# A change to a kernel

A Trainium2 kernel in raw Bass. Each change is traced through the code before it is run; then its result is given, and at the end why.

## The inputs

From the reference program:

~~~python
D_MODEL = 1024
BATCH = 1
SEQ = 1024
DEPTH = 2
DEC_BATCH = 8
DEC_SEQ = 8
PAST_LEN = 256
PAGE_SIZE = 128
N_A = DEPTH // 2
N_B = DEPTH - N_A
RET_HEADS = 8
RET_DK = D_MODEL // RET_HEADS
RET_DV = 2 * RET_DK
RET_QK_W = RET_HEADS * RET_DK
RET_V_W = RET_HEADS * RET_DV
RET_IN_W = 2 * RET_QK_W + 2 * RET_V_W
RET_CHUNK = 128
ROPE_BASE = 10000.0
SB_HEADS = 16
SB_DH = D_MODEL // SB_HEADS
SB_W = SB_HEADS * SB_DH
SB_IN_W = 2 * SB_W
SB_QBLOCK = 128
SB_BIAS_INIT = -6.0
EPS = 1e-6
kernel_name = "yoco_retention_stickbreaking_step"
F32 = jnp.float32
_drawn_inputs = setup_inputs
def setup_inputs(seed: int = 0) -> dict:
    key = jax.random.key(seed)
    ks = jax.random.split(key, 24)
    n_pages = PAST_LEN // PAGE_SIZE
    n_used = DEC_BATCH * n_pages
    n_pool = n_used + max(n_used // 4, 1)
    nrm = jax.random.normal
    page_table = jax.random.permutation(ks[0], n_pool)[:n_used].reshape(DEC_BATCH, n_pages).astype(jnp.int32)
    return {
        "x_prompt": nrm(ks[1], (BATCH, SEQ, D_MODEL), F32),
        "x_sample": nrm(ks[2], (DEC_BATCH, DEC_SEQ, D_MODEL), F32),
        "state_ret": 0.1 * nrm(ks[3], (N_A, DEC_BATCH, RET_HEADS, RET_DK, RET_DV), F32),
        "cache_k": nrm(ks[4], (n_pool, PAGE_SIZE, SB_HEADS, SB_DH), F32),
        "cache_v": nrm(ks[5], (n_pool, PAGE_SIZE, SB_HEADS, SB_DH), F32),
        "page_table": page_table,
        "c_prompt": nrm(ks[6], (BATCH, D_MODEL), F32),
        "c_sample": nrm(ks[7], (DEC_BATCH, D_MODEL), F32),
        "ada_w": nrm(ks[8], (DEPTH, D_MODEL, 3 * D_MODEL), F32) * D_MODEL ** -0.5,
        "ada_b": 0.01 * nrm(ks[9], (DEPTH, 3 * D_MODEL), F32),
        "norm_g": 1.0 + 0.05 * nrm(ks[10], (DEPTH, D_MODEL), F32),
        "ret_w_in": nrm(ks[11], (N_A, D_MODEL, RET_IN_W), F32) * D_MODEL ** -0.5,
        "ret_norm_g": 1.0 + 0.05 * nrm(ks[12], (N_A, RET_V_W), F32),
        "ret_w_out": nrm(ks[13], (N_A, RET_V_W, D_MODEL), F32) * RET_V_W ** -0.5,
        "kv_norm_g": 1.0 + 0.05 * nrm(ks[14], (D_MODEL,), F32),
        "w_kv": nrm(ks[15], (D_MODEL, 2 * SB_W), F32) * D_MODEL ** -0.5,
        "sb_q_g": 1.0 + 0.05 * nrm(ks[16], (N_B, SB_DH), F32),
        "sb_k_g": 1.0 + 0.05 * nrm(ks[17], (SB_DH,), F32),
        "sb_w_in": nrm(ks[18], (N_B, D_MODEL, SB_IN_W), F32) * D_MODEL ** -0.5,
        "sb_w_out": nrm(ks[19], (N_B, SB_W, D_MODEL), F32) * SB_W ** -0.5,
        "sb_bias": SB_BIAS_INIT + 0.5 * nrm(ks[20], (N_B, SB_HEADS), F32),
    }
def setup_inputs(seed=0):
    import zlib
    import numpy as np
    out = dict(_drawn_inputs(seed))
    spreads = {}
    factors = {'ret_norm_g': 2.675, 'sb_q_g': 42.999, 'sb_bias': 5.026}
    for name, (base, spread) in spreads.items():
        noise = np.random.default_rng([zlib.crc32(name.encode()), seed]).standard_normal(out[name].shape)
        drawn = base * np.exp(spread * noise) if base else spread * noise
        out[name] = __import__('jax').numpy.asarray(drawn.astype(out[name].dtype))
    for name, factor in factors.items():
        out[name] = (out[name] * factor).astype(out[name].dtype)
    return out
~~~

## The kernel

This version passes the check below. Parts that the changes do not touch are left out, as marked.

~~~python
import math
from contextlib import ExitStack
import concourse.bass as bass
from concourse import mybir
from concourse.alu_op_type import AluOpType as ALU
ACT = mybir.ActivationFunctionType
AX = mybir.AxisListType
F32 = mybir.dt.float32
F32R = mybir.dt.float32r
I32 = mybir.dt.int32
P = 128
D = 1024
KD = D // P
SEQ = 1024
NPT = SEQ // P
NT = NPT + 1
DB, DS = 8, 8
# ... lines 18 to 23 left out
DK, DV = 128, 256
AH = 16
DH = 64
NB = 512
EPS = 1e-6
FAR = -2.0 ** 30
def semaphores(nc, ctx, *prefixes):
    made = []
    def named(prefix):
        def sem(name):
            made.append(nc.alloc_semaphore(f"{prefix}_{name}"))
            return made[-1]
# ... lines 36 to 58 left out
def build_program(nc, t_in, t_out):
    ctx = ExitStack()
    with ctx:
        persist = Persistent(nc, ctx, t_in)
        banks = ExitStack()
        at = nc.sbuf_base
        with ExitStack() as joined:
            hw_sem, rt_sem, ro_sem, kq_sem = semaphores(nc, joined, "hw", "rt", "ro", "kq")
            with ExitStack() as layer:
# ... lines 68 to 70 left out
                block = joined.enter_context(nc.Block(no_gpsimd_drain=True))
                first = FirstWeights(nc, "ro", t_in["ret_w_out"][0], H * DV // P)
                ahead = RetainedAhead(nc, at, banks.enter_context(nc.psum_tensor("rt_acc", [P, 2, NB], F32)), first)
                kept = retention_heads(nc, t_in, t_out, persist, h, head, first, ahead, block, rt_sem)
            late = ExitStack()
            late_sem = semaphores(nc, late, "pa")
            with ExitStack() as middle:
                pairs = PairBuffers(nc)
# ... lines 79 to 85 stand in the diff
        first = FirstWeights(nc, "ao", t_in["sb_w_out"][0], KD)
        sa = SampleBuffers(nc, proj.kept)
        held = Held(nc, sa, pairs, ctx.enter_context(nc.psum_tensor("z", [P, 2, NB], F32)))
        attention(nc, t_in, t_out, persist, proj, first, sa, held, pairs, kq_stored, late, late_sem)
        output(nc, t_in, t_out, persist, first, sa, held)
class Persistent:
    def __init__(self, nc, ctx, t_in):
        def sb(name, shape, dt=F32):
            return ctx.enter_context(nc.sbuf_tensor(name, shape, dt))
# ... lines 95 to 98 left out
        self.gate = sb("gate", [NC, 2, D])
        self.parts = nc.alloc_sbuf_tensor_at("kq_parts", [P, 2, NB // P, P], F32R, offset=gate_at)
        self.cond_t = sb("cond_t", [P, KD, NC])
        self.norm_g = sb("norm_g", [P, KD])
        self.ret_g = sb("ret_g", [P, 2 * KD])
        self.k_gain = sb("k_gain", [P, DH])
        self.q_gain = sb("q_gain", [P, DH])
# ... lines 106 to 113 stand in the diff
        self.attended = nc.dram_tensor("attended", (D, NT * P), F32, kind="Internal").ap()
class Modulated:
    def __init__(self, nc, ctx):
        self.hi = ctx.enter_context(nc.sbuf_tensor("rt_h_hi", [P, KD, SEQ + 2 * NS], F32R))
        self.lo, self.raw = overlaid(nc, ctx, "rt_h_lo", "rt_h_raw", [P, KD, SEQ])
        self.raw_s = ctx.enter_context(nc.sbuf_tensor("rt_h_raw_s", [P, KD, NS], F32))
class HeadWeights:
    QKV = 2 * DK + DV
    def __init__(self, nc, loaded):
        QKV = self.QKV
        self.loaded = loaded
        self.at = at = at_top(nc, 2 * KD * (QKV + DV) * 4)
        self.g_hi = nc.alloc_sbuf_tensor_at("rt_g_hi", [P, KD, DV], F32R, offset=at)
        self.g_lo = nc.alloc_sbuf_tensor_at("rt_g_lo", [P, KD, DV], F32R, offset=at + KD * DV * 4)
        self.g_raw = nc.alloc_sbuf_tensor_at("rt_g_raw", [P, KD, DV], F32, offset=at + KD * DV * 4)
        at += 2 * KD * DV * 4
        self.w_hi = nc.alloc_sbuf_tensor_at("rt_w_hi", [P, KD, QKV], F32R, offset=at)
# ... lines 131 to 137 left out
def opening(nc, t_in, ps, h, head):
    ctx = ExitStack()
    with ctx:
        def sb(name, shape, dt=F32):
            return ctx.enter_context(nc.sbuf_tensor(f"op_{name}", shape, dt))
        sem = semaphores(nc, ctx, "op")
# ... lines 144 to 161 left out
        def bank(name, n=1):
            return ctx.enter_context(nc.psum_tensor(f"op_{name}", [P, n, NB], F32))
# ... lines 164 to 172 left out
        block = ctx.enter_context(nc.Block(no_gpsimd_drain=True))
        @block.sync
        def _(sp):
# ... lines 176 to 187 left out
        def _(pool):
# ... lines 189 to 198 left out
            for l in range(2):
                pool.dma_start(ps.gate[:, l, :], t_in["ada_b"][l:l + 1, 2 * D:3 * D].to_broadcast([NC, D])).then_inc(bias_loaded, 16)
            pool.dma_start(ps.k_gain[:], t_in["sb_k_g"].rearrange("(o n) -> o n", o=1).to_broadcast([P, DH])).then_inc(bias_loaded, 16)
            pool.dma_start(ps.q_gain[:], t_in["sb_q_g"].to_broadcast([P, DH])).then_inc(bias_loaded, 16)
# ... lines 203 to 207 left out
        def _(act):
# ... lines 209 to 221 left out
        def _(pe):
# ... lines 223 to 255 left out
        def _(dve):
# ... lines 257 to 303 left out
def tile_preparation(nc, ps, sem, sets, x, xn, full, squares, small, tr, proj, xn_free, h_free):
    ss, root, rstd = small[:, 0], small[:, 1], small[:, 2]
    squared, rooted, inverted, scaled = sem("x_squared"), sem("x_rooted"), sem("x_inverted"), sem("x_scaled")
    turned, sample_scaled, full_ready = sem("turned_x"), sem("sample_scaled"), sem("full_ready")
    h_hi_s, h_lo_s = sem("h_hi_s"), sem("h_lo_s")
    EARLY = proj.EARLY
# ... lines 310 to 314 left out
    def act_slot(act, n, s):
# ... lines 316 to 333 left out
        if here(n, t):
            q = order(n, t)
            act.wait_ge(full_ready, q + 1)
            h_free(act, n, t)
            nc.scalar.copy(proj.hi(t), full[:, q % 2, :, 0:rows(t)]).then_inc(h_hi_s, 1)
    def pe_slot(pe, n, s):
        t = s - 1
        if here(n, t):
            r, q = rows(t), order(n, t)
            pe.wait_ge(scaled, q + 1)
            if q >= 2:
                pe.wait_ge(full_ready, q - 1)
# ... lines 346 to 379 left out
def product(nc, dst, h_hi, h_lo, w_hi, w_lo, t, before=None):
# ... lines 381 to 395 left out
        self.stored, self.gates_loaded, self.first_lo = stored, gates_loaded, first_lo
# ... lines 397 to 415 left out
def retention_heads(nc, t_in, t_out, ps, h_in, w_of, first, ahead, block, sem):
    ctx = ExitStack()
    with ctx:
        def sb(name, shape, dt=F32):
            return ctx.enter_context(nc.sbuf_tensor(f"rt_{name}", shape, dt))
# ... lines 421 to 463 left out
        def bank(name, n=1):
            return ctx.enter_context(nc.psum_tensor(f"rt_{name}", [P, n, NB], F32))
        acc, acc_g = ahead.acc, bank("acc_g", 2)
        tr, sc, out, st = bank("tr"), bank("sc"), bank("out"), bank("st")
        consts = sem("consts")
# ... lines 469 to 474 left out
        rooted, inverted, rated, stored, cleared = sem("rooted"), sem("inverted"), sem("rated"), sem("stored"), sem("cleared")
        o_turned, o_out, last_stored = sem("o_turned"), sem("o_out"), sem("last_stored")
# ... lines 477 to 479 left out
        gates_stored, gates_loaded = sem("gates_stored"), sem("gates_loaded")
# ... lines 481 to 491 left out
        GATES = 5
        G_PARTS = [(0, 0), (0, 1), (1, 0), None, (1, 1), (2, 0), (2, 1), (3, 0), (3, 1)]
# ... lines 494 to 505 left out
        def _(sp):
# ... lines 507 to 543 left out
        def _(pool):
# ... lines 545 to 571 left out
        def _(pe):
# ... lines 573 to 629 left out
            def gates(i, ks):
# ... lines 631 to 668 left out
            def head(h, first=False):
# ... lines 670 to 691 left out
                for t in range(NT):
# ... lines 693 to 696 left out
                    else:
                        i, half = G_PARTS[t]
# ... lines 699 to 721 left out
        def _(act):
# ... lines 723 to 726 left out
            def take(h, t):
                r, kind = rows(t), 0 if t < NPT else 1
# ... lines 729 to 839 left out
        def _(dve):
# ... lines 841 to 866 left out
            def split_samples():
                dve.wait_ge(sample_hi, 1)
                nc.vector.tensor_tensor(h_hi[:, :, SEQ + NS:], h_raw_s[:], h_hi[:, :, SEQ:SEQ + NS].bitcast(F32), ALU.subtract).then_inc(h_lo_s, 1)
# ... lines 870 to 873 left out
            def gate_part(h):
                dve.wait_ge(gate_made, h + 2)
                for c in range(4):
                    gate = ps.gate[:, 0, c * DV:(c + 1) * DV]
# ... lines 878 to 911 left out
            def update(h, t):
# ... lines 913 to 922 left out
                else:
                    join(h)
                    dve.wait_ge(new_free, h + 1)
                    for n, src in enumerate((acc[:, 0], acc[:, 1], st[:, 0], tr[:, 0])):
                        pair = slice(2 * n, 2 * n + 2)
# ... lines 928 to 938 left out
            def split_w(h, q):
                dve.wait_ge(w_hi_s, h * 4 + (q + 1))
                part = slice(2 * q, 2 * q + 2)
                nc.vector.tensor_tensor(w_lo[:, part, :], w_raw[:, part, :], w_hi[:, part, :].bitcast(F32),
                                        ALU.subtract).then_inc(w_lo_s, 1)
            def split_g(h, q):
                dve.wait_ge(g_hi_s, h * 2 + (q + 1))
                part = slice(4 * q, 4 * q + 4)
                nc.vector.tensor_tensor(g_lo[:, part, :], g_raw[:, part, :], g_hi[:, part, :].bitcast(F32),
                                        ALU.subtract).then_inc(g_lo_s, 1)
# ... lines 949 to 977 left out
            def rest_ahead():
                dve.wait_ge(ahead_hi, 1)
                lo, hi, own = ahead.a_lo[:, 1], ahead.a_hi[:, 1], ahead.own
                nc.vector.tensor_tensor(lo[:, 0:own, :], ahead.a_raw[:, 1, 0:own, :], hi[:, 0:own, :].bitcast(F32), ALU.subtract)
                nc.vector.tensor_tensor(lo[:, own:, :], o_t[:, :, P:2 * P], hi[:, own:, :].bitcast(F32), ALU.subtract)
            def head(h, last, opens=False):
# ... lines 984 to 1026 left out
                if last:
                    take_turned(h, 4)
                    for k in range(first.KT):
                        dve.wait_ge(first_hi, k + 1)
                        dve.wait_ge(first_made, k + 1)
                        nc.vector.tensor_tensor(first.lo[:, k, :], first.raw[:, k, :], ahead.w_hi[:, k, :].bitcast(F32),
                                                ALU.subtract).then_inc(first_lo, 1)
# ... lines 1034 to 1039 left out
            dve.wait_ge(consts, 80)
# ... lines 1041 to 1053 left out
class SampleBuffers:
# ... lines 1055 to 1059 left out
    def __init__(self, nc, at):
# ... lines 1061 to 1076 left out
        self.k_t = sb("k_t", [P, 2, HP, NK])
# ... lines 1078 to 1080 left out
        self.o_own = sb("o_own", [P, 2, GR, DH])
# ... lines 1082 to 1087 left out
    def load_page(self, sp, t_in, cache, dst, entry, signal):
        page = sp.value_load(self.pages[0:1, bass.ds(entry, 1)], min_val=0, max_val=t_in[cache].shape[0] - 1)
        sp.dma_start(dst, t_in[cache][bass.ds(page, 1)].rearrange("o s h d -> (o s) (h d)")).then_inc(signal, 16)
class PairBuffers:
    def __init__(self, nc):
        self.at = at = -(-nc.sbuf_base // 32) * 32
        def sb(name, shape, dt=F32):
            nonlocal at
# ... lines 1096 to 1101 stand in the diff
        self.g_t = sb("g_t", [P, 2, SEQ])
        self.far_below = sb("far_below", [P, P])
        self.far_r = sb("far_r", [P, P], F32R)
# ... lines 1105 to 1109 left out
        self.queries_at = at
        self.q_lo = sb("q_lo0", [P, 2, SEQ], F32R)
        self.g_out = sb("g_out", [P, 2, NB])
# ... lines 1113 to 1125 stand in the diff
    def __init__(self, nc, sa, pairs, z):
        self.z = z
        self.at = pairs.at
        self.w_hi = nc.alloc_sbuf_tensor_at("ao_w_hi0", [P, KD, NB], F32R, offset=pairs.at)
        assert pairs.gates_at >= pairs.at + KD * NB * 4
        assert DB * sa.HP * sa.GW >= 2 * D
        self.gate_p = nc.alloc_sbuf_tensor_at("ao_gate_p", [P, D], F32, offset=sa.q_diag_at)
        self.gate_s = nc.alloc_sbuf_tensor_at("ao_gate_s", [NS, D], F32, offset=sa.q_diag_at + D * 4)
        self.scaled = nc.alloc_sbuf_tensor_at("ao_scaled", [P, 2, NB], F32, offset=pairs.gates_at)
        at = pairs.gates_at + SEQ * 4
        self.own_raw = nc.alloc_sbuf_tensor_at("ao_own_raw", [P, SEQ], F32, offset=at)
        self.own_lo = nc.alloc_sbuf_tensor_at("ao_own_lo", [P, SEQ], F32R, offset=at)
        self.a_hi = nc.alloc_sbuf_tensor_at("ao_a_hi", [P, NPT, KD, P], F32R, offset=pairs.queries_at)
        at = pairs.queries_at + KD * SEQ * 4
# ... lines 1140 to 1143 left out
        self.lo = nc.alloc_sbuf_tensor_at("ao_a_lo1", shape, F32R, offset=sa.freed)
    def hi(self, t):
        return self.a_hi[:, (t - self.FIRST - 1) % NPT]
def attention(nc, t_in, t_out, ps, proj, first, sa, held, pairs, kq_stored, ctx, sem):
    with ctx:
        def sb(name, shape, dt=F32):
            return ctx.enter_context(nc.sbuf_tensor(f"pa_{name}", shape, dt))
        PAIRS = AH // 2
        UNITS = PAIRS * NPT
        def where(u):
            pair, i = u // NPT, u % NPT
# ... lines 1155 to 1181 left out
        sb("pairs", [P, (pairs.end - pairs.at) // 4])
# ... lines 1183 to 1188 left out
        k_t = [pairs.k_t, sb("k_t1", [P, 2, SEQ], F32R)]
        q_hi = [pairs.q_hi, sb("q_hi1", [P, 2, SEQ], F32R)]
        q_lo = [pairs.q_lo, sb("q_lo1", [P, 2, SEQ], F32R)]
# ... lines 1192 to 1195 left out
        def bank(name, n=1):
            return ctx.enter_context(nc.psum_tensor(f"pa_{name}", [P, n, NB], F32))
# ... lines 1198 to 1201 left out
        stored = [sem("stored0"), sem("stored1")]
# ... lines 1203 to 1219 left out
        block = ctx.enter_context(nc.Block(no_gpsimd_drain=True))
# ... lines 1221 to 1258 left out
        def kq_landed(engine):
            for n, count in enumerate(KQ_STORES):
                engine.wait_ge(kq_stored[n], 16 * count)
        v_rows = t_out["v_prompt"][0].rearrange("(t p) h d -> p t (h d)", p=P)
        @block.sync
        def _(sp):
            def load_pair(pair):
                if pair >= 2:
                    sp.wait_ge(scored, ends[NPT * (pair - 1) - 1] + 1)
                load_heads(sp, ps, pair, k_t[pair % 2], q_hi[pair % 2], q_lo[pair % 2], heads_loaded[pair % 2])
            def load_v(pair):
                if pair >= 2:
                    sp.wait_ge(attended, sums_done(ends[NPT * (pair - 1) - 1]))
                src = v_rows[:, :, pair * 2 * DH:(pair + 1) * 2 * DH]
                sp.dma_start(v2[:, pair % 2], src).then_inc(loaded["v"][pair % 2], 16)
            def load_g(pair):
                if pair >= 2:
                    sp.wait_ge(stored[pair % 2], 16 * (pair // 2))
# ... lines 1277 to 1279 left out
                sp.dma_start(g_t[:, pair % 2, :], ps.g_cols[pair * P:(pair + 1) * P, 0:SEQ]).then_inc(loaded["g"][pair % 2], 16)
# ... lines 1281 to 1311 left out
            turned_at = {max(p for p in page_slots if page_slots[p][0] == b) + 1: b for b in range(DB)}
# ... lines 1313 to 1336 left out
            for n in range(2):
                sp.wait_ge(stored[n], 16 * len(range(n, PAIRS - 1, 2)))
# ... lines 1339 to 1344 left out
        def _(pool):
            def store_gates(t):
                pool.wait_ge(g_ready, t + 1)
                half = ps.g_cols[NB:2 * NB, :]
# ... lines 1349 to 1354 left out
            def store(pair):
                pool.wait_ge(gated, pair + 1)
# ... lines 1357 to 1369 left out
        def _(pe):
# ... lines 1371 to 1393 left out
            def score(p):
# ... lines 1395 to 1408 left out
                pair, t = where(at.u)
# ... lines 1410 to 1433 left out
            def attend(p):
# ... lines 1435 to 1443 left out
                pair, t = where(at.u)
# ... lines 1445 to 1536 left out
            for k in range(KD):
                pe.wait_ge(wo_lo_s, k + 1)
                lo = held.lo[:, 1, k, :] if k < held.LOADED else held.own_lo[:, t * P:(t + 1) * P]
# ... lines 1540 to 1543 left out
        def _(act):
# ... lines 1545 to 1631 left out
        def _(dve):
# ... lines 1633 to 1703 left out
            def gate(u):
                pair, t = where(u)
# ... lines 1706 to 1755 left out
            def rest_a(t):
                dve.wait_ge(a_hi_s, t - held.FIRST)
                cols, hi = slice(t * P, (t + 1) * P), held.hi(t)
# ... lines 1759 to 1773 left out
def retained_out(nc, t_in, ps, first, x, rated, proj, ahead, kept, block, sem):
    ctx = ExitStack()
    with ctx:
        def sb(name, shape, dt=F32):
            return ctx.enter_context(nc.sbuf_tensor(f"ro_{name}", shape, dt))
# ... lines 1779 to 1804 left out
        normed, turned, full_ready, h_hi_s, h_lo_s = sem("normed"), sem("turned"), sem("full_ready"), sem("h_hi_s"), sem("h_lo_s")
# ... lines 1806 to 1808 left out
        EARLY = proj.EARLY
# ... lines 1810 to 1818 left out
        def _(sp):
# ... lines 1820 to 1829 left out
            sp.wait_ge(kept.stored, (H - 1) * 64 + 32)
# ... lines 1831 to 1845 left out
        def _(pe):
            def turn(t):
                pe.wait_ge(normed, t + 1)
                if t:
                    pe.wait_ge(full_ready, t)
# ... lines 1851 to 1853 left out
            for s, (n, t) in enumerate(steps):
# ... lines 1855 to 1859 left out
                for k in range(KT):
# ... lines 1861 to 1866 left out
                    hi, lo = w_hi[:, slot(n, k), :], w_lo[n][:, k, :]
# ... lines 1868 to 1877 left out
        def _(act):
# ... lines 1879 to 1892 left out
            def split_h(t):
                act.wait_ge(full_ready, t + 1)
                nc.scalar.copy(proj.hi(t), full[:]).then_inc(h_hi_s, 1)
            def split_a(s, q):
                r, ks = rows(steps[s][1]), slice(KH * q, KH * (q + 1))
                act.wait_ge(a_loaded[s % 2], 16 * ((s - 2) // 2 + 1))
                nc.scalar.copy(a_hi[:, s % 2, ks, 0:r], a_raw[:, s % 2, ks, 0:r]).then_inc(a_hi_s, 1)
            def split_w(n, k):
                act.wait_ge(w_loaded[k // KH], 16)
                nc.scalar.copy(w_hi[:, slot(n, k), :], w_raw[n][:, k, :]).then_inc(hi_s, 1)
# ... lines 1903 to 1924 left out
            for k in range(KD):
                if k == proj.FREE_ROWS:
                    act.wait_ge(handed.head_read, 1)
                nc.scalar.copy(proj.first_hi(k), proj.first_raw[:, k, :]).then_inc(handed.first_hi, 1)
        @block.vector
        def _(dve):
            def rest_a(s, q):
                r, ks = rows(steps[s][1]), slice(KH * q, KH * (q + 1))
                dve.wait_ge(a_hi_s, HALVES * (s - 2) + q + 1)
                hi, raw = a_hi[:, s % 2, ks, 0:r], a_raw[:, s % 2, ks, 0:r]
                dst = a_lo[:, s % 2, ks, :] if r == P else a_hi[:, s % 2, ks, NS:P]
                nc.vector.tensor_tensor(dst, raw, hi.bitcast(F32), ALU.subtract).then_inc(a_lo_s, 1)
            def rest_w(n, k):
                dve.wait_ge(hi_s, k + 1)
                nc.vector.tensor_tensor(w_lo[n][:, k, :], w_raw[n][:, k, :], w_hi[:, slot(n, k), :].bitcast(F32),
                                        ALU.subtract).then_inc(lo_s, 1)
# ... lines 1941 to 1944 left out
            def fill(t):
# ... lines 1946 to 1951 left out
                last.then_inc(full_ready, 1)
            def rest_h(t):
                dve.wait_ge(h_hi_s, t + 1)
                nc.vector.tensor_tensor(proj.lo(t), full[:], proj.hi(t).bitcast(F32), ALU.subtract).then_inc(h_lo_s, 1)
# ... lines 1956 to 2001 left out
            for k in range(KD):
# ... lines 2003 to 2005 left out
                nc.vector.tensor_tensor(proj.first_lo[:, k, :], proj.first_raw[:, k, :], proj.first_hi(k).bitcast(F32),
                                        ALU.subtract).then_inc(handed.first_lo, 1)
            add(LAST)
        return handed
KQ_STEPS = 7 * NT
K_CHUNKS, Q_CHUNKS = (1, 2), (4, 5)
def rows_stored(s):
    return not (s // NT in Q_CHUNKS and s % NT < NPT)
# ... lines 2014 to 2020 stand in the diff
        def sb(name, shape, dt=F32):
            return ctx.enter_context(nc.sbuf_tensor(f"kq_{name}", shape, dt))
        def out_rows(name):
            return (t_out[name + "_prompt"][0].rearrange("s h d -> s (h d)"),
                    t_out[name + "_sample"].rearrange("b i h d -> (b i) (h d)"))
# ... lines 2026 to 2032 stand in the diff
        squares = sb("squares", [P, 2, NB])
        ss = sb("ss", [P, 2, HC])
        root = sb("root", [P, 2, HC])
# ... lines 2036 to 2042 left out
        gates_turned, gates_ready = sem("gates_turned"), sem("gates_ready")
        w_loaded = [sem("w_loaded0"), sem("w_loaded1")]
        hi_s, lo_s, made = sem("w_hi_s"), sem("w_lo_s"), sem("made")
# ... lines 2046 to 2052 stand in the diff
        k_out, v_out, q_out = out_rows("k"), out_rows("v"), scratch(ps.q_rows)
        w_kv, w_qg = t_in["w_kv"], t_in["sb_w_in"][0]
        chunks = [(w_kv, 2, None, ACT.Copy, v_out), (w_kv, 0, ps.k_gain, None, k_out),
                  (w_kv, 1, ps.k_gain, None, k_out), (w_kv, 3, None, ACT.Copy, v_out),
                  (w_qg, 0, ps.q_gain, None, q_out), (w_qg, 1, ps.q_gain, None, q_out),
                  (w_qg, 2, None, ACT.Silu, None), (w_qg, 3, None, None, None)]
        SWITCH, GATES = 4, 6
        steps = [(c, t) for c in range(len(chunks) - 1) for t in ([NPT, *range(NPT)] if c == GATES else range(NT))]
        assert len(steps) == KQ_STEPS
# ... lines 2062 to 2065 left out
        def normed_before(s):
            return len([1 for c, t in steps[:s] if chunks[c][2] is not None])
        def last_use(s):
            return 16 * len([r for r in range(s % 2, s, 2) if rows_stored(r)])
        def out_free(engine, s):
            if s >= 2:
                engine.wait_ge(stored[s % 2], last_use(s))
                if s - 2 in steps_turned(s):
# ... lines 2074 to 2079 stand in the diff
            if n == 1:
                act.wait_ge(made, (SWITCH - 1) * NT + t + 1)
            elif t < 4:
                act.wait_ge(handed.first_lo, KD)
# ... lines 2084 to 2086 left out
        def slots_at(s):
# ... lines 2088 to 2090 left out
            if (SWITCH - 1) * NT <= s < (SWITCH - 1) * NT + SLOTS:
                found.append((1, s - (SWITCH - 1) * NT))
# ... lines 2093 to 2097 left out
        full_flat = full[:].rearrange("p a k c -> p (a k c)")
        def ada_tile(j):
            return (xn_flat, full_flat)[j % 2][:, 0:CG * CW]
# ... lines 2101 to 2107 stand in the diff
            return ps.g_cols[t // 2 * P:(t // 2 + 1) * P, t % 2 * NB:(t % 2 + 1) * NB]
        @block.sync
        def _(sp):
# ... lines 2111 to 2116 left out
            for c, (w, n, _, _, _) in enumerate(chunks):
                if c >= 2:
                    sp.wait_ge(made, (c - 1) * NT)
                if c:
# ... lines 2121 to 2127 stand in the diff
                    sp.wait_ge(h_ready, NT - proj.EARLY)
                    load_ada(0)
                    load_ada(1)
                elif c == 2:
                    for j in range(2, KD + 2):
                        load_ada(j)
                elif c == 3:
                    for j in range(KD + 2, ADA_STEPS):
# ... lines 2136 to 2143 stand in the diff
            sp.wait_ge(heads_loaded, 16 * HEAD_LOADS)
            sp.wait_ge(taken, len(steps))
            t = steps[-1][1]
            sp.dma_start(gates_to(t), out[:, (len(steps) - 1) % 2, :]).then_inc(last_stored, 16)
        @block.tensor
        def _(pe):
            def turn_rows(s, m):
                pe.wait_ge(ready, normed_before(s + 1))
                if m:
                    pe.wait_ge(parts_lo, m)
                if s == SWITCH * NT:
                    pe.wait_ge(full_ready, 2 * NT - proj.EARLY - 1)
                for d in range(NB // P):
                    last = nc.tensor.transpose(turned_bank(s)[:, d * P:(d + 1) * P], out[:, s % 2, d * P:(d + 1) * P], ps.ident[:])
# ... lines 2158 to 2163 left out
            for s, (c, t) in enumerate(steps):
# ... lines 2165 to 2173 left out
                if c == SWITCH or c == 0 and t >= proj.EARLY:
                    pe.wait_ge(h_ready, (c // SWITCH) * NT + t + 1 - proj.EARLY)
# ... lines 2176 to 2190 left out
                if s == ADA_ADD + 3:
                    pe.wait_ge(mod_ready, 1)
                    pe.wait_ge(parts_lo, len(steps_turned(s)))
# ... lines 2194 to 2209 left out
        def _(act):
            def split(c, q):
# ... lines 2212 to 2214 left out
                nc.scalar.copy(w_hi[c % 2][:, part, :], raw[:, part, :]).then_inc(hi_s, 1)
            act.wait_ge(handed.made, RO_STEPS - 1)
            for s, (c, t) in enumerate(steps):
# ... lines 2218 to 2223 left out
                if chunks[c][2] is not None:
# ... lines 2225 to 2228 left out
                    if t < NPT:
                        nc.scalar.activation(squares[:, m % 2, :], acc[:, s % 4, :], ACT.Square).then_inc(squared, 1)
                        nc.scalar.copy(y[:, m % 2, :], acc[:, s % 4, :]).then_inc(taken, 1)
# ... lines 2232 to 2236 left out
                    nc.scalar.activation(root[0:r, m % 2, :], ss[0:r, m % 2, :], ACT.Sqrt, scale=1.0 / DH,
                                         bias=ps.eps[0:r]).then_inc(rooted, 1)
                else:
# ... lines 2240 to 2244 left out
                        act.wait_ge(merged, c + 1)
                        src = dst
                    nc.scalar.activation(dst, src, chunks[c][3]).then_inc(taken, 1)
# ... lines 2248 to 2256 stand in the diff
                    act.wait_ge(consts, 32)
                    nc.scalar.copy(pairs.far_r[:], pairs.far_below[:])
                    nc.scalar.copy(pairs.ident_r[:], ps.ident[:])
        @block.vector
        def _(dve):
            def split(c, q):
                raw = w_raw[c % 2]
                dve.wait_ge(hi_s, SPLITS * (c - 1) + q + 1)
                part = slice(KS * q, KS * (q + 1))
                nc.vector.tensor_tensor(w_lo[c % 2][:, part, :], raw[:, part, :], w_hi[c % 2][:, part, :].bitcast(F32),
                                        ALU.subtract).then_inc(lo_s, 1)
            for s, (c, t) in enumerate(steps):
# ... lines 2269 to 2286 left out
                if chunks[c][2] is not None:
                    m, head_gain = normed_before(s), chunks[c][2]
# ... lines 2289 to 2295 left out
                    nc.vector.tensor_tensor(heads(squares, m), heads(y, m), rstd[0:r, m % 2, :].unsqueeze(2).to_broadcast([r, HC, DH]),
                                            ALU.mult).then_inc(own, 1)
                    dve.wait_ge(own, 2 * m + 2)
                    out_free(dve, s)
# ... lines 2300 to 2305 stand in the diff
                    for n in range(2 * CG):
                        c0, c1, mid = n * CW, (n + 1) * CW, min(max(2 * D, n * CW), (n + 1) * CW)
                        src = tr[32 * (n % CG):32 * (n % CG) + NC, n // CG, 0:CW]
                        if mid > c0:
                            last = nc.vector.tensor_tensor(xn_flat[0:NC, c0:mid], src[:, 0:mid - c0], full_flat[0:NC, c0:mid], ALU.add)
                        if mid < c1:
                            gate = ps.gate[:, 1, mid - 2 * D:c1 - 2 * D]
                            last = nc.vector.tensor_tensor(gate, src[:, mid - c0:CW], gate, ALU.add)
                    last.then_inc(mod_added, 1)
                if s == ADA_ADD + 2:
                    dve.wait_ge(mod_turned, 1)
                    m = tr[:, 2, 0:2 * KD * NC].rearrange("p (s k c) -> p s k c", s=2, k=KD)
                    nc.vector.tensor_copy(ps.shift[:, 2, :, :], m[:, 0])
# ... lines 2319 to 2329 stand in the diff
                    dve.wait_ge(consts, 32)
                    bias_row, low = pairs.bias_row, slice(P // 2, P)
                    nc.vector.tensor_copy(pairs.bias[:, 0], bias_row[:])
                    nc.vector.tensor_scalar(pairs.bias[:, 1], bias_row[:], -1.0, None, ALU.mult)
                    nc.vector.tensor_scalar(pairs.share[:], ps.ident[:], 0.0, 2.0 / P, ALU.mult, ALU.add)
                    nc.vector.tensor_scalar(pairs.bias_parts[:], bias_row[:], DH ** 0.5, None, ALU.mult).then_inc(bias_hi_s, 1)
                    dve.wait_ge(bias_hi_s, 1)
                    nc.vector.scalar_tensor_tensor(pairs.bias_parts[low], bias_row[low], DH ** 0.5,
                                                   pairs.bias_parts[low].bitcast(F32), ALU.mult, ALU.subtract)
        @block.gpsimd
        def _(pool):
# ... lines 2341 to 2350 stand in the diff
                c0 = (n % 2) * NB
                if turned_at(s) is not None:
                    store_parts(s - 1, turned_at(s))
                if not rows_stored(s):
                    continue
                if head_gain is not None:
                    pool.wait_ge(ready, normed_before(s + 1))
                elif c == GATES and t == NPT:
# ... lines 2359 to 2363 left out
                if c != GATES:
                    to = dst[0 if t < NPT else 1][r0:r0 + r, c0:c0 + NB]
                elif t < NPT:
                    to = gates_to(t)
                else:
                    to = ps.g_cols[0:NB, SEQ:SEQ + NS].rearrange("(d p) c -> p d c", p=P)
                    src = gates_s.rearrange("p (d c) -> p d c", d=4)
                pool.dma_start(to, src).then_inc(stored[s % 2], 16)
# ... lines 2372 to 2386 left out
        at = at_top(nc, KT * NB * 4)
        self.lo = nc.alloc_sbuf_tensor_at(f"{tag}_w_lo0", [P, KT, NB], F32R, offset=at)
# ... lines 2389 to 2392 left out
def overlaid(nc, ctx, name, raw_name, shape):
    at = nc.sbuf_base
    lo = ctx.enter_context(nc.sbuf_tensor(name, shape, F32R))
    return lo, nc.alloc_sbuf_tensor_at(raw_name, shape, F32, offset=at)
class Projection:
    EARLY = 2
# ... lines 2399 to 2402 left out
        at = at_top(nc, 2 * NS * KD * 4 + 2 * SEQ * KD * 4 + 4 * KD * NB * 4)
        self.at = at
# ... lines 2405 to 2429 left out
    def hi(self, t):
        return self.h[:, (t + 4) % NPT, 0] if t < NPT else self.h_s[:, :, 0:NS]
    def lo(self, t):
        return self.h[:, (t + 4) % NPT, 1] if t < NPT else self.h_s[:, :, NS:2 * NS]
    def half(self, n, part, k):
# ... lines 2435 to 2441 left out
def tile_product(nc, dst, proj, c, t, before):
    for k in range(KD):
        before(k)
        w_hi, w_lo = proj.rows_of(c, k)
        hi = proj.hi(t)[:, k, :] if t < NPT else proj.h_s[:, k, :]
        nc.tensor.matmul(dst, hi, w_hi, start=k == 0, stop=False)
# ... lines 2448 to 2454 left out
def output(nc, t_in, t_out, ps, first, sa, held):
    ctx = ExitStack()
    with ctx:
        def sb(name, shape, dt=F32):
            return ctx.enter_context(nc.sbuf_tensor(f"ao_{name}", shape, dt))
        sem = semaphores(nc, ctx, "ao")
        NH = D // NB
        AR, MADE = 4, 2
        FIRST, LOADED = held.FIRST, held.LOADED
# ... lines 2464 to 2479 left out
        stored, last_stored = sem("stored"), sem("last_stored")
        block = ctx.enter_context(nc.Block(no_gpsimd_drain=True))
# ... lines 2482 to 2491 left out
        def _(sp):
# ... lines 2493 to 2504 left out
            sp.dma_start(t_out["y_prompt"][0][t * P:(t + 1) * P, :], x[:, t, :]).then_inc(last_stored, 16)
            sp.wait_ge(last_stored, 16)
        @block.tensor
        def _(pe):
            for s, (n, t) in enumerate(steps):
# ... lines 2510 to 2516 left out
                for k in range(KD):
                    if n and t == order[0]:
                        pe.wait_ge(lo_s, k + 1)
                    hi = held.hi(t)[:, k, :] if t < NPT else a_s[:, k, :]
                    nc.tensor.matmul(dst, hi, w_hi[n][:, k, :], start=k == 0, stop=False)
                    last = nc.tensor.matmul(dst, hi, w_lo[n][:, k, :], start=False, stop=t == NPT and k == KD - 1)
                    if t < NPT:
                        lo = lo_of(t)[:, k, :] if k < LOADED else held.own_lo[:, t * P:(t + 1) * P]
# ... lines 2525 to 2527 left out
        def _(act):
            def split_a(t):
                if t < FIRST:
                    act.wait_ge(a_loaded[t], 16)
                if t < NPT:
                    nc.scalar.copy(held.hi(t)[:, 0:LOADED], raw_of(t))
                    nc.scalar.copy(held.hi(t)[:, LOADED], held.own_raw[:, t * P:(t + 1) * P]).then_inc(a_hi_s, 1)
                else:
                    nc.scalar.copy(a_s[:, :, 0:NS], sa.o_t[:]).then_inc(a_hi_s, 1)
            def split_w(k):
                act.wait_ge(w_loaded, 16)
                nc.scalar.copy(w_hi[1][:, k, :], second_raw[:, k, :]).then_inc(hi_s, 1)
# ... lines 2540 to 2548 left out
        def _(dve):
            def rest_a(i):
                t = prepared[i]
                dve.wait_ge(a_hi_s, i + 1)
                if t < NPT:
                    cols, hi = slice(t * P, (t + 1) * P), held.hi(t)
                    nc.vector.tensor_tensor(lo_of(t), raw_of(t), hi[:, 0:LOADED].bitcast(F32), ALU.subtract)
                    nc.vector.tensor_tensor(held.own_lo[:, cols], held.own_raw[:, cols], hi[:, LOADED].bitcast(F32),
                                            ALU.subtract).then_inc(a_lo_s, 1)
                else:
                    nc.vector.tensor_tensor(a_s[:, :, NS:], sa.o_t[:], a_s[:, :, 0:NS].bitcast(F32), ALU.subtract).then_inc(a_lo_s, 1)
            def rest_w(k):
                dve.wait_ge(hi_s, k + 1)
                nc.vector.tensor_tensor(second_lo[:, k, :], second_raw[:, k, :], w_hi[1][:, k, :].bitcast(F32), ALU.subtract).then_inc(lo_s, 1)
# ... lines 2563 to 2602 left out
        def _(pool):
# ... lines 2604 to 2610 left out
def shape_constants():
    import numpy as np
    f = np.float32
    half = DK // 2
# ... lines 2615 to 2622 left out
    for kind, chunk in ((0, P), (1, DS)):
# ... lines 2624 to 2667 left out
~~~

## The check

Each version is built for the chip and then run in the instruction-level simulator with its race detector on. The run must end, and the outputs must be finite and agree with the reference within bounds. A version can fail by a data race, a semaphore race, a deadlock, NaN or inf, wrong values, a read of memory that it has not written, or a refusal by the build. The simulator fills memory that was never written with NaN and refuses most reads of bytes that still belong to an earlier tile.

## Change 1, to the kernel above

~~~diff
--- before.py
+++ after.py
@@ -79,7 +79,7 @@
                 rated = middle.enter_context(nc.sbuf_tensor("rated", [P, 3, NT], F32))
                 x = middle.enter_context(nc.sbuf_tensor("x", [P, NT, D], F32))
                 proj = Projection(nc)
-                kq_stored = [late_sem(name) for name in ("kq_stored0", "kq_stored1", "kq_last_stored", "kq_parts")]
+                kq_stored = [late_sem(name) for name in ("kq_stored0", "kq_stored1", "kq_last_stored", "kq_parts0", "kq_parts1", "kq_parts_k")]
                 with banks:
                     handed = retained_out(nc, t_in, persist, first, x, rated, proj, ahead, kept, block, ro_sem)
                 shared_kv_and_queries(nc, t_in, t_out, persist, x, rated, proj, pairs, kq_stored, handed, block, kq_sem)
@@ -106,8 +106,8 @@
         self.eps = sb("eps", [P, 1])
         self.retained = nc.dram_tensor("retained", (H * DV, NT * P), F32, kind="Internal").ap()
         self.q_rows = nc.dram_tensor("q_rows", (NT * P, D), F32, kind="Internal").ap()
-        self.k_cols = nc.dram_tensor("k_cols", (2, D, SEQ), F32, kind="Internal").ap()
-        self.q_cols = nc.dram_tensor("q_cols", (2, D, SEQ), F32, kind="Internal").ap()
+        self.k_cols = nc.dram_tensor("k_cols", (2, 2 * NB // P, P, SEQ), F32, kind="Internal").ap()
+        self.q_cols = nc.dram_tensor("q_cols", (2, 2 * NB // P, P, SEQ), F32, kind="Internal").ap()
         self.g_cols = nc.dram_tensor("g_cols", (D, NT * P), F32, kind="Internal").ap()
         self.x_mid = nc.dram_tensor("x_mid", (NT * P, D), F32, kind="Internal").ap()
         self.gates = nc.dram_tensor("gates", (2, NC, D), F32, kind="Internal").ap()
@@ -1096,6 +1096,7 @@
             made = nc.alloc_sbuf_tensor_at(f"pa_{name}", shape, dt, offset=at)
             at += -(-4 * math.prod(shape[1:]) // 32) * 32
             return made
+        self.parts = nc.alloc_sbuf_tensor_at("kq_parts_q", [P, 2, 2, NB // P, P], F32R, offset=at)
         self.k_t = sb("k_t0", [P, 2, SEQ], F32R)
         self.q_hi = sb("q_hi0", [P, 2, SEQ], F32R)
         self.gates_at = at
@@ -1113,13 +1114,15 @@
         self.end = at
 HEAD_LOADS = 12
 def load_heads(sp, ps, pair, k_t, q_hi, q_lo, signal):
+    HB = NB // P
+    half, block = pair // HB, pair % HB
     for hh in range(2):
-        cols = slice((2 * pair + hh) * DH, (2 * pair + hh + 1) * DH)
+        dims = slice(hh * DH, (hh + 1) * DH)
         for part in range(2):
-            half = slice(part * DH, (part + 1) * DH)
-            sp.dma_start(k_t[half, hh, :].bitcast(F32), ps.k_cols[part, cols, :]).then_inc(signal, 16)
-            sp.dma_start(q_hi[half, hh, :].bitcast(F32), ps.q_cols[0, cols, :]).then_inc(signal, 16)
-            sp.dma_start(q_lo[half, hh, :].bitcast(F32), ps.q_cols[1, cols, :]).then_inc(signal, 16)
+            to = slice(part * DH, (part + 1) * DH)
+            sp.dma_start(k_t[to, hh, :].bitcast(F32), ps.k_cols[half, part * HB + block, dims, :]).then_inc(signal, 16)
+            sp.dma_start(q_hi[to, hh, :].bitcast(F32), ps.q_cols[half, block, dims, :]).then_inc(signal, 16)
+            sp.dma_start(q_lo[to, hh, :].bitcast(F32), ps.q_cols[half, HB + block, dims, :]).then_inc(signal, 16)
 class Held:
     FIRST = NPT // 2
     LOADED = KD - 1
@@ -2014,7 +2017,7 @@
 def steps_turned(s):
     return [r for r in range(s) if r // NT in K_CHUNKS + Q_CHUNKS and r % NT < NPT]
 KQ_STORES = (*(len([r for r in range(n, KQ_STEPS - 1, 2) if rows_stored(r)]) for n in range(2)), 1,
-             2 * len(steps_turned(KQ_STEPS)))
+             *(len(Q_CHUNKS) * NPT // 2 for _ in range(2)), len(K_CHUNKS) * NPT)
 def shared_kv_and_queries(nc, t_in, t_out, ps, x, rated, proj, pairs, kq_stored, handed, block, sem):
     ctx = ExitStack()
     with ctx:
@@ -2026,7 +2029,7 @@
         def scratch(ap):
             return ap[0:SEQ, :], ap[SEQ:SEQ + NS, :]
         w_hi, w_lo, w_raw = proj.w_hi, proj.w_lo, proj.w_raw
-        parts = ps.parts
+        K_TURNS = len(K_CHUNKS) * NPT
         HC = NB // DH
         RO_STEPS = 2 * NT
         y = sb("y", [P, 2, NB])
@@ -2046,7 +2049,7 @@
         taken, squared, summed, rooted, normed, ready = (sem("taken"), sem("squared"), sem("summed"), sem("rooted"),
                                                          sem("normed"), sem("ready"))
         own, upper, merged = sem("own"), sem("upper"), sem("merged")
-        stored, last_stored, parts_stored = kq_stored[0:2], *kq_stored[2:4]
+        stored, last_stored, parts_stored = kq_stored[0:2], kq_stored[2], kq_stored[3:6]
         rows_turned, parts_hi, parts_lo = sem("rows_turned"), sem("parts_hi"), sem("parts_lo")
         ada_loaded, ada_used = [sem("ada_loaded0"), sem("ada_loaded1")], sem("ada_used")
         bias_loaded, mod_added, mod_turned, mod_ready = sem("bias_loaded"), sem("mod_added"), sem("mod_turned"), sem("mod_ready")
@@ -2074,6 +2077,16 @@
                     engine.wait_ge(rows_turned, len(steps_turned(s - 1)))
         def turned_at(s):
             return len(steps_turned(s - 1)) if s - 1 in steps_turned(s) else None
+        def parts_of(m):
+            return ps.parts if m < K_TURNS else pairs.parts[:, m % 2]
+        def parts_free(act, m):
+            if 0 < m < K_TURNS:
+                act.wait_ge(parts_stored[2], 16 * m)
+            elif m >= K_TURNS + 2:
+                act.wait_ge(parts_stored[m % 2], 16 * ((m - K_TURNS) // 2))
+            if m >= K_TURNS:
+                act.wait_ge(x_stored, 32)
+                act.wait_ge(full_ready, NT + 5 - proj.EARLY)
         def turned_bank(s):
             return tr[:, 3, :] if s // NT in K_CHUNKS else tr[:, 1, :]
         def h_free(act, n, t):
@@ -2101,7 +2114,7 @@
         act_slot, pe_slot, dve_slot, rest_slot, full_ready, h_ready = tile_preparation(
             nc, ps, sem, [1, 2], lambda t: x[0:rows(t), t, :], xn, full, squares[:].rearrange("p a b -> p (a b)"), rated,
             lambda q: tr[:, 2 * (q % 2):2 * (q % 2) + 2, :].rearrange("p a (k c) -> p (a k) c", c=P), proj, xn_free, h_free)
-        x_stored, consts = sem("x_stored"), sem("consts")
+        x_stored, gates_stored, consts = sem("x_stored"), sem("gates_stored"), sem("consts")
         heads_loaded, bias_hi_s = sem("heads_loaded"), sem("bias_hi_s")
         assert nc.sbuf_base <= proj.first_at, (nc.sbuf_base, proj.first_at)
         def gates_to(t):
@@ -2121,7 +2134,7 @@
                     sp.dma_start(w_raw[c % 2][:], w.rearrange("(k p) n -> p k n", p=P)[:, :, n * NB:(n + 1) * NB]).then_inc(w_loaded[c % 2], 16)
                 if c == SWITCH + 1:
                     sp.wait_ge(mod_ready, 1)
-                    sp.dma_start(ps.gates[1], ps.gate[:, 1, :]).then_inc(x_stored, 16)
+                    sp.dma_start(ps.gates[1], ps.gate[:, 1, :]).then_inc(gates_stored, 16)
                 if c == 1:
                     sp.dma_start(ps.x_mid[0:SEQ, :].rearrange("(t p) d -> p t d", p=P), x[:, 0:NPT, :]).then_inc(x_stored, 16)
                     sp.dma_start(ps.x_mid[SEQ:SEQ + NS, :], x[0:NS, NPT, :]).then_inc(x_stored, 16)
@@ -2136,8 +2149,11 @@
                         load_ada(j)
                     sp.wait_ge(ada_used, ADA_STEPS)
                     sp.dma_start(full_flat[0:NC, 0:2 * D], t_in["ada_b"][1:2, 0:2 * D].to_broadcast([NC, 2 * D])).then_inc(bias_loaded, 16)
-            sp.wait_ge(x_stored, 48)
-            sp.wait_ge(parts_stored, 32 * len(steps_turned((SWITCH + 1) * NT)))
+            sp.wait_ge(x_stored, 32)
+            sp.wait_ge(gates_stored, 16)
+            sp.wait_ge(parts_stored[2], 16 * K_TURNS)
+            for n in range(2):
+                sp.wait_ge(parts_stored[n], 16 * len(Q_CHUNKS) * NPT // 2)
             sp.dma_start(pairs.far_below[:], t_in["far_below"]).then_inc(consts, 16)
             sp.dma_start(pairs.bias_row[:], t_in["sb_bias"].to_broadcast([P, AH])).then_inc(consts, 16)
             load_heads(sp, ps, 0, pairs.k_t, pairs.q_hi, pairs.q_lo, heads_loaded)
@@ -2248,9 +2264,8 @@
                 m = turned_at(s)
                 if m is not None:
                     act.wait_ge(rows_turned, m + 1)
-                    if m:
-                        act.wait_ge(parts_stored, 32 * m)
-                    nc.scalar.copy(parts[:, 0].rearrange("p d c -> p (d c)"), turned_bank(s - 1)).then_inc(parts_hi, 1)
+                    parts_free(act, m)
+                    nc.scalar.copy(parts_of(m)[:, 0].rearrange("p d c -> p (d c)"), turned_bank(s - 1)).then_inc(parts_hi, 1)
                 if 3 <= t < 3 + SPLITS and c + 1 < len(chunks):
                     split(c + 1, t - 3)
                 if c == GATES and t == AHEAD_AT:
@@ -2300,6 +2315,11 @@
                     nc.vector.tensor_tensor(heads(out, s), heads(squares, m), head_gain[0:r].unsqueeze(1).to_broadcast([r, HC, DH]),
                                             ALU.mult).then_inc(ready, 1)
                     dve.sem_inc(normed, 1)
+                m = turned_at(s)
+                if m is not None:
+                    dve.wait_ge(parts_hi, m + 1)
+                    hi, lo = (parts_of(m)[:, n].rearrange("p d c -> p (d c)") for n in range(2))
+                    nc.vector.tensor_tensor(lo, turned_bank(s - 1), hi.bitcast(F32), ALU.subtract).then_inc(parts_lo, 1)
                 if s == ADA_ADD:
                     dve.wait_ge(ada_used, ADA_STEPS)
                     dve.wait_ge(bias_loaded, 16)
@@ -2319,11 +2339,6 @@
                     nc.vector.scalar_tensor_tensor(ps.gain[:, 2, :, :], m[:, 1], 1.0, ps.norm_g[:].unsqueeze(2).to_broadcast([P, KD, NC]),
                                                    ALU.add, ALU.mult).then_inc(mod_ready, 1)
                     dve.wait_ge(mod_ready, 1)
-                m = turned_at(s)
-                if m is not None:
-                    dve.wait_ge(parts_hi, m + 1)
-                    hi, lo = (parts[:, n].rearrange("p d c -> p (d c)") for n in range(2))
-                    nc.vector.tensor_tensor(lo, turned_bank(s - 1), hi.bitcast(F32), ALU.subtract).then_inc(parts_lo, 1)
                 if 3 <= t < 3 + SPLITS and c + 1 < len(chunks):
                     split(c + 1, t - 3)
                 if c == GATES and t == AHEAD_AT:
@@ -2341,10 +2356,8 @@
             def store_parts(s, m):
                 pool.wait_ge(parts_lo, m + 1)
                 c, t = steps[s]
-                half = slice((chunks[c][1] % 2) * NB, (chunks[c][1] % 2 + 1) * NB)
-                for n in range(2):
-                    to = (ps.k_cols if c in K_CHUNKS else ps.q_cols)[n, half, t * P:(t + 1) * P].rearrange("(d p) c -> p d c", p=P)
-                    pool.dma_start(to, parts[:, n].bitcast(F32)).then_inc(parts_stored, 16)
+                to = (ps.k_cols if c in K_CHUNKS else ps.q_cols)[chunks[c][1] % 2, :, :, t * P:(t + 1) * P].rearrange("e p c -> p e c")
+                pool.dma_start(to, parts_of(m).rearrange("p n d c -> p (n d) c").bitcast(F32)).then_inc(parts_stored[2 if m < K_TURNS else m % 2], 16)
             for s, (c, t) in enumerate(steps[:-1]):
                 r = rows(t)
                 _, n, head_gain, _, dst = chunks[c]
~~~

### Trace

1. The hunks, in order.
 - `kq_stored` grows to six names: `kq_parts0`, `kq_parts1`, `kq_parts_k`.
 - `k_cols` and `q_cols` become (2, 8, 128, 1024) DRAM tensors.
 - `pairs.parts`, [P,2,2,4,128] F32R, is placed at the start of the pair region without advancing `at`.
 - `load_heads` indexes the new layout.
 - `KQ_STORES` becomes six counts.
 - `parts = ps.parts` becomes `K_TURNS`, and `parts_stored` becomes a list of three semaphores.
 - `parts_of` and `parts_free` are new.
 - `gates_stored` splits off from `x_stored`.
 - SP's final waits change.
 - ACT's hi copy uses `parts_free` and `parts_of`.
 - DVE's lo subtract moves ahead of the `ADA_ADD` blocks.
 - Pool's `store_parts` issues one DMA instead of two.

2. Turn numbering. `steps_turned` takes chunks 1, 2, 4, 5 with t < 8, so m = 0..15 are K and m = 16..31 are Q. `K_TURNS` = 2*8 = 16. The first Q turn is m = 16, handled at s = 37 for step 36. The last is m = 31, for step 52, handled at s = 53. Parity m%2 gives 8 Q turns per slot. The new counts are `2 * 8 // 2` = 8, 8, and 16 for K. Six counts meet six semaphores in `kq_landed`: 128, 128 and 256, one +16 per turn, since `store_parts` now issues one DMA.

3. Layout. The store writes `[chunks[c][1] % 2, :, :, t*P:(t+1)*P]` as p, e, c = [128, 8, 128], from "p n d c -> p (n d) c", so e = n*4 + d. For pair 5, `half` = 1 and `block` = 1: K part 1 reads e = 5, `q_hi` e = 1, `q_lo` e = 5. Head columns are 5*128 + hh*64 = 512 + 1*128 + hh*64, which is half 1, d = 1, p = hh*64. For pair 0 everything is 0 or 4, and for pair 7, half 1 and block 3. Loads and store agree. Each of the 12 loads still moves [64, 1024], so `HEAD_LOADS` stands.

4. Is the store legal? Both sides are [128, 8, 128], with the partition alone in dim 0 on the SBUF side and a contiguous last dim of 128 fp32. It goes from Pool with F32 on both sides, so no cast is involved. For K, `parts_of(m)` returns the tensor `ps.parts` itself and `.rearrange` is called on it without a slice; elsewhere such calls follow an index. The printed lines do not settle the handle's methods, so a small doubt about the build stays.

5. Reuse of `ps.parts` for K. For m = 1, ACT waits `parts_stored[2]` >= 16, which is store 0; for m = 15, >= 240, which is stores 0..14. Store m cannot be issued before `parts_lo` m+1, which follows the hi copy of m. One DMA is in flight on the semaphore at a time, so no other increment can meet the wait. DVE's lo write follows `parts_hi`, so ACT's wait covers it too.

6. Reuse of the Q slots. m = 16 and 17 take fresh slots 0 and 1. m = 18 waits `parts_stored[0]` >= 16*((18-16)//2) = 16, store 16. m = 19 waits `parts_stored[1]` >= 16. m = 31 waits >= 16*7 = 112, stores 17 to 29. Store 18 cannot start before that wait has passed, so each semaphore again counts one transfer in flight.

7. What lies under `pairs.parts`? It holds 2*2*4*128*4 = 8192 bytes, exactly `k_t0`. `PairBuffers` only computes addresses, and `rated` (108 bytes) and `x` are allocated next from the same base. So slot 0 covers `rated` and part of x tile 0, and slot 1 covers the rest of tile 0 and most of tile 1. Are those bytes still live at m = 16?

8. The x DMA reads. SP issues two x_mid stores at c == 1, each +16 on `x_stored`. With the gate store moved to `gates_stored`, 32 means both landed. ACT waits 32, and DVE's lo follows through `parts_hi`. SP issued them long before s = 37, so no cycle forms.

9. The x compute reads. Set 2 is prepared from slot 0 at s = 27. By the `h_ready` count, order(1,t) = 9 - 2 + t, so `full_ready` >= 12 means t = 4 is filled. Tiles 0 and 1 were then scaled and their squares taken. This closes x.

10. `rated` is the harder part, because its columns 5..8 serve tiles beyond the one waited for. The ACT hi copy for m = 16 writes bytes 0..2047, over all of `rated`. Can tile 8 still need its `rstd`? ACT also waits `rows_turned` >= 17. PE's turn of step 36 waits `full_ready` >= 2*9-2-1 = 15, tile 7 filled. In `pe_slot`, `t = s - 1`, so tile 8 is transposed at slot 9, that is s = 36, after `pe.wait_ge(scaled, q + 1)` with q = 15. The turn's `rows_turned` must come before ACT's step 37. If the turn of step 36 stands after slot 9 in PE order, it carries the scale of tile 8, hence the last `rstd` read. The exact placement of slots and turn in the PE loop is left out, as are ACT's scale lines. The turn also waits `ready` of step 36, later in DVE's order than step 35, where slot 8 falls. The printed evidence favours order.

11. The moved DVE subtract. It now waits `parts_hi` before the `ADA_ADD` work. ACT's hi copy needs `rows_turned`, the stores, and earlier work; PE's turn needs `ready` and `parts_lo` of m. Nothing printed in that chain needs `mod_added` or `mod_ready` of the same step: PE's `mod_ready` wait comes at `ADA_ADD + 3`, after DVE's `ADA_ADD + 2`. No cycle. The subtract still reads `turned_bank(s - 1)` and then signals `parts_lo`, which PE waits on before reusing the bank.

12. SP's tail. It waits `x_stored` 32, `gates_stored` 16, `parts_stored[2]` 256 and 16*2*8//2 = 128 on each Q slot, all reachable. Only then does `load_heads` overwrite `k_t0`, so the last parts DMAs have read their bytes. It also reads `k_cols` and `q_cols` only after every store of them landed. Three semaphores are added; the total cannot be formed from the printed lines.

13. Weighing. Indices, counts and semaphores agree. The riskiest new access is the m = 16 hi copy over `rated` and x; `act.wait_ge(x_stored, 32)`, the `full_ready` wait and the `rows_turned` chain through `pe.wait_ge(scaled, q + 1)` close it, with part of the order unseen. The forecast is that the version passes; a race there or a build refusal over the handle's `rearrange` are the remaining risks.

Verdict before the run: it passes the check (chance of passing: 77 in 100).

### Result

The version passed the check.

## Why change 1 passed

A near version failed with a semaphore race:

~~~text
SemaphoreRace: Activation (I-7304) waits for semaphore $160 pa_kq_parts >= 272, which can be met by Pool (I-8362) (incremented it to 272) and also by Pool (I-8368) (incremented it to 320): on hardware the wait may pass after either.
~~~

From that version to this one (the hunks that bear on the fault; 2 others are left out):

~~~diff
--- before.py
+++ after.py
@@ -80,5 +80,5 @@
                 x = middle.enter_context(nc.sbuf_tensor("x", [P, NT, D], F32))
                 proj = Projection(nc)
-                kq_stored = [late_sem(name) for name in ("kq_stored0", "kq_stored1", "kq_last_stored", "kq_parts")]
+                kq_stored = [late_sem(name) for name in ("kq_stored0", "kq_stored1", "kq_last_stored", "kq_parts0", "kq_parts1", "kq_parts_k")]
                 with banks:
                     handed = retained_out(nc, t_in, persist, first, x, rated, proj, ahead, kept, block, ro_sem)
@@ -1097,5 +1097,5 @@
             at += -(-4 * math.prod(shape[1:]) // 32) * 32
             return made
-        self.parts = nc.alloc_sbuf_tensor_at("kq_parts_q", [P, 4, 2, NB // P, P], F32R, offset=at)
+        self.parts = nc.alloc_sbuf_tensor_at("kq_parts_q", [P, 2, 2, NB // P, P], F32R, offset=at)
         self.k_t = sb("k_t0", [P, 2, SEQ], F32R)
         self.q_hi = sb("q_hi0", [P, 2, SEQ], F32R)
@@ -2050,5 +2050,5 @@
                                                          sem("normed"), sem("ready"))
         own, upper, merged = sem("own"), sem("upper"), sem("merged")
-        stored, last_stored, parts_stored = kq_stored[0:2], *kq_stored[2:4]
+        stored, last_stored, parts_stored = kq_stored[0:2], kq_stored[2], kq_stored[3:6]
         rows_turned, parts_hi, parts_lo = sem("rows_turned"), sem("parts_hi"), sem("parts_lo")
         ada_loaded, ada_used = [sem("ada_loaded0"), sem("ada_loaded1")], sem("ada_used")
@@ -2079,10 +2079,10 @@
             return len(steps_turned(s - 1)) if s - 1 in steps_turned(s) else None
         def parts_of(m):
-            return ps.parts if m < K_TURNS else pairs.parts[:, m % 4]
+            return ps.parts if m < K_TURNS else pairs.parts[:, m % 2]
         def parts_free(act, m):
-            if 0 < m <= K_TURNS:
-                act.wait_ge(parts_stored, 16 * m)
-            elif m >= K_TURNS + 4:
-                act.wait_ge(parts_stored, 16 * (m - 3))
+            if 0 < m < K_TURNS:
+                act.wait_ge(parts_stored[2], 16 * m)
+            elif m >= K_TURNS + 2:
+                act.wait_ge(parts_stored[m % 2], 16 * ((m - K_TURNS) // 2))
             if m >= K_TURNS:
                 act.wait_ge(x_stored, 32)
@@ -2356,5 +2358,5 @@
                 c, t = steps[s]
                 to = (ps.k_cols if c in K_CHUNKS else ps.q_cols)[chunks[c][1] % 2, :, :, t * P:(t + 1) * P].rearrange("e p c -> p e c")
-                pool.dma_start(to, parts_of(m).rearrange("p n d c -> p (n d) c").bitcast(F32)).then_inc(parts_stored, 16)
+                pool.dma_start(to, parts_of(m).rearrange("p n d c -> p (n d) c").bitcast(F32)).then_inc(parts_stored[2 if m < K_TURNS else m % 2], 16)
             for s, (c, t) in enumerate(steps[:-1]):
                 r = rows(t)
~~~

The place most likely to break is the reuse of the Q slots, where Pool stores overlap. The rule, from the Trainium skill's DMA page: one semaphore per in-flight slot, since completions of later DMAs can fill an earlier DMA's count.

The near version had four slots and one semaphore, with `act.wait_ge(parts_stored, 16 * (m - 3))`. The message's 272 is 16*17, so m = 20, meant for stores 0 to 16. Turns 17 to 19 waited on no parts store, so stores 17 to 19 could be in flight too. The twentieth increment, store 19, is the Pool instruction I-8368 that reached 320; I-8362, which reached 272, is store 16.

Here `parts_stored[2 if m < K_TURNS else m % 2]` gives each slot its own count, and K a third. `act.wait_ge(parts_stored[m % 2], 16 * ((m - K_TURNS) // 2))` at m = 18 asks 16 of slot 0. Store 18 needs `parts_lo`, hence ACT's hi copy after that wait. So each semaphore has one store in flight when ACT waits on it. For K, `16 * m` holds likewise. Two slots match the new `[P, 2, 2, NB // P, P]`.

The trace in hindsight. The forecast was right. Steps 5 and 6 decided it: one transfer in flight per semaphore at each ACT wait. The recount holds: 8 Q stores per slot (128), 16 K stores (256), and m = 31 waiting 112 for stores 17 to 29. Step 6's "Store 18 cannot start before that wait has passed" follows the m = 31 wait, which is the wrong one: store 18 is held by the m = 18 wait, 16 on slot 0.

Steps 9, 10 and 11 rested partly on left-out lines: the definition of `order`, ACT's scale lines and PE's turn order are not printed. The slot numbers are no guess: `found.append((1, s - (SWITCH - 1) * NT))` puts slot 0 at s = 27 and slot 9 at s = 36, with only the value of `SLOTS` left out. The pass settles for the checker step 4's build doubt over the handle's `rearrange`, and the `rated` and x overlay under the run's schedule; it settles nothing for the chip.

To carry over. When a change lets several stores be in flight over rotating slots, check for every wait that each increment it does not count is ordered after the wait or after the increments it counts; one semaphore per slot gives this here, where one running total did not.
